# A change to a kernel

A Trainium2 kernel in Tile. Each change is traced through the code before it is run; then its result is given, and at the end why.

## The inputs

From the reference program:

~~~python
D_MODEL = 1024
BATCH = 1
SEQ = 512
DEPTH = 1
GRID_W = 64
CTX_LEN = 256
N_MIX_GROUPS = 4
D_GROUP = D_MODEL // N_MIX_GROUPS
D_MIX = N_MIX_GROUPS * D_GROUP
A_HEADS = 4
A_QK = 32
A_V = D_GROUP // A_HEADS
Q_BLOCK = 128
ROPE_BASE = 10000.0
B_HEADS = 4
B_DIM = D_GROUP // B_HEADS
WIN_R = 8
WIN_C = 16
POOL_SIZES = (2, 4, 8, 16)
POOL_CH = D_GROUP // len(POOL_SIZES)
HY_CH = D_GROUP
HY_ORDER = 2
HY_SHORT = 3
HY_BANDS = 16
HY_EMB = 1 + 2 * HY_BANDS
HY_HIDDEN = 64
HY_SIN_FREQ = 1.0
HY_MIN_DECAY = math.log(1e-2) / 1.5
HY_MAX_DECAY = math.log(1e-2) / 0.3
D_IN = 2 * A_HEADS * 2 * A_QK + A_HEADS * A_V + 3 * B_HEADS * B_DIM + D_GROUP + (HY_ORDER + 1) * HY_CH
N_EXPERTS = 16
N_EXPERT_GROUPS = 4
TOPK_GROUPS = 1
TOP_K = 2
D_EXPERT = 512
EPS = 1e-6
F32 = jnp.float32
DEPTH_2 = 2
N_META = 16
BLOCK = 128
META_PAD = BLOCK - N_META
RMS_EPS = 1e-6
NEG_INF = -1e30
LRU_WIDTH = D_MODEL // 2
LRU_HEADS = 8
LRU_BLOCK_W = LRU_WIDTH // LRU_HEADS
CONV_W = 4
LRU_C = 8.0
def setup_inputs(seed=0):
    out = dict(first_inputs(seed))
    for name, value in second_inputs(seed + 1).items():
        if name != "x":
            out[name + "_2"] = value
    return out
def setup_inputs(seed=0):
    import zlib
    import numpy as np
    out = dict(_drawn_inputs(seed))
    spreads = {}
    factors = {'a_lambda': 8.0,
     'b_rpb': 8.0,
     'mix_norm_ab_2': 3.708,
     'lru_b_a_2': 44.077,
     'lru_b_i_2': 32.54,
     'q_norm_2': 8.0,
     'k_norm_2': 8.0,
     'attn_sinks_2': 200.0,
     'mix_norm_ret_2': 75.863,
     'lru_conv_b_2': 4.927,
     'ffn_norm_2': 8.0}
    for name, (base, spread) in spreads.items():
        noise = np.random.default_rng([zlib.crc32(name.encode()), seed]).standard_normal(out[name].shape)
        drawn = base * np.exp(spread * noise) if base else spread * noise
        out[name] = jnp.asarray(drawn.astype(out[name].dtype))
    for name, factor in factors.items():
        out[name] = (out[name] * factor).astype(out[name].dtype)
    return out
~~~

## The kernel

This version passes the check below. Parts that the changes do not touch are left out, as marked.

~~~python
import itertools
import math
from contextlib import ExitStack
import numpy as np
import concourse.bass as bass
import concourse.tile as tile
from concourse import mybir
P = 128
def f32(a):
    return np.ascontiguousarray(a, dtype=np.float32)
SMALLS = [("ada_b", 48), ("n1g", 8), ("n2g", 8), ("fing", 8), ("pscale", 2), ("hsw", 18), ("hsb", 6),
          ("hskip", 4), ("subln", 1), ("fb1", 1), ("fb2", 1), ("rb", 16), ("alam", 128), ("mnab", 8),
          ("ffng", 16), ("mnret", 8), ("cw", 16), ("cb", 4), ("ba", 4), ("bi", 4), ("lam", 4), ("qn", 1),
          ("kn", 1), ("sinks", 8)]
OFF, _o = {}, 0
for _n, _w in SMALLS:
    OFF[_n] = (_o, _o + _w)
    _o += _w
NSM = _o
NT = 528
SWA_ORDER = [0, 4, 1, 5, 2, 6, 3, 7]
def cols(v, n):
    return np.asarray(v).reshape(n, P).T
def bc(v):
    v = np.asarray(v).reshape(-1)
    return np.broadcast_to(v[None], (P, v.size))
def chunks(w, width):
    w = np.asarray(w)
    k, m = w.shape
    kt = k // P
    return w.reshape(kt, P, m // width, width).transpose(2, 1, 0, 3).reshape(m // width, P, kt * width)
def host_layout(I):
    I = {k: np.asarray(v) for k, v in I.items()}
    d = {}
    sm = {
# ... lines 36 to 40 left out
        "subln": np.tile(I["a_subln_g"][0], 2)[:, None], "fb1": np.tile(I["hy_f_b1"][0], 2)[:, None],
        "fb2": np.tile(I["hy_f_b2"][0], 2)[:, None], "rb": bc(I["router_b"]), "alam": bc(I["a_lambda"][0]),
# ... lines 43 to 47 left out
        "lam": cols(I["lru_lambda_2"][0], 4), "qn": np.tile(I["q_norm_2"][0], 2)[:, None],
        "kn": np.tile(I["k_norm_2"][0], 2)[:, None], "sinks": bc(I["attn_sinks_2"][0]),
# ... lines 50 to 69 left out
    T = np.zeros((2, 64, 4, 16, 64), np.float32)
# ... lines 71 to 106 left out
    for l in range(2):
        W = I["ffn_w_gu_2"][l]
        gg, uu = chunks(W[:, :2816], P), chunks(W[:, 2816:], P)
        gu.append(np.stack([gg, uu], axis=1))
        D = I["ffn_w_down_2"][l].reshape(2, 11, P, 8, P).transpose(0, 3, 2, 1, 4).reshape(16, P, 11 * P)
# ... lines 112 to 115 left out
def rope_tab(npos, rot, theta):
    half = rot // 2
    inv = np.power(np.float32(theta), -np.arange(half, dtype=np.float32) / np.float32(half)).astype(np.float32)
    ang = (np.arange(npos, dtype=np.float32)[:, None] * inv[None]).astype(np.float32).astype(np.float64)
    return np.cos(ang), np.sin(ang)
def consts():
# ... lines 122 to 124 left out
    U = np.triu(np.ones((P, P)), 1)
    PA = np.zeros((P, P))
# ... lines 127 to 134 left out
    maskB = np.tile(np.where(inw, 0.0, -1e30), (2, 1))
# ... lines 136 to 142 left out
    cand_e = np.broadcast_to(np.tile(np.arange(16), 3)[None], (P, 48))
    cand_q = np.broadcast_to(np.repeat(np.arange(1, 4), 16)[None], (P, 48))
    tok = np.arange(P)[:, None] + 128 * np.arange(4)[None]
    PB = np.zeros((P, P))
# ... lines 147 to 180 left out
    co = np.tile(np.concatenate([co, co]), (4, 1))
    si = np.tile(np.concatenate([si, si]), (4, 1))
# ... lines 183 to 187 left out
    L = 512
# ... lines 189 to 198 left out
    C, S = np.cos(fa), -np.sin(fa)
# ... lines 200 to 204 left out
    CN = C[:, :128].copy()
# ... lines 206 to 223 left out
    C2, S2 = np.tile(C2, (2, 1)), np.tile(S2, (2, 1))
# ... lines 225 to 227 left out
    T = np.zeros((4, P, NT))
# ... lines 229 to 243 left out
AF = mybir.ActivationFunctionType
ALU = mybir.AluOpType
X = mybir.AxisListType.X
PSUM = bass.MemoryType.PSUM
DRAM = bass.MemoryType.DRAM
EPS = 1e-6
class Bld:
    def __init__(self, tc, A, coff):
        self.tc, self.nc, self.A, self.coff = tc, tc.nc, A, coff
        self.n = 0
    def nm(self, s):
        self.n += 1
        return f"{s}_{self.n}"
    def t(self, pool, shape, dt=F32, tag=None, bufs=None):
        kw = {}
        if bufs is not None:
            kw["bufs"] = bufs
        return pool.tile(shape, dt, name=self.nm(tag or "t"), tag=tag, **kw)
    def split(self, hi, lo, src, lo_eng=None, hi_eng=None):
        nc = self.nc
        if hi_eng is None:
            nc.scalar.copy(hi, src)
        else:
            hi_eng.tensor_copy(hi, src)
        (lo_eng or nc.vector).tensor_tensor(lo, src, hi.bitcast(F32), op=ALU.subtract)
    def mm3(self, out, terms):
        nc = self.nc
        n = len(terms)
        for i, (lh, ll, rh, rl) in enumerate(terms):
            nc.tensor.matmul(out, lh, rh, start=i == 0, stop=False)
            nc.tensor.matmul(out, lh, rl, start=False, stop=False)
            nc.tensor.matmul(out, ll, rh, start=False, stop=i == n - 1)
    def rsqrt_small(self, pool, ssq, n, inv_n, eps=EPS):
        nc = self.nc
        v = self.t(pool, [P, n], tag="rs_v", bufs=2)
        nc.vector.tensor_scalar(v, ssq, inv_n, eps, op0=ALU.mult, op1=ALU.add)
        r = self.t(pool, [P, n], tag="rs_r", bufs=4)
        nc.gpsimd.tensor_tensor(r, v, self.mhalf[:, :n], op=ALU.pow)
        return r
def load_split(b, ring, src, width=1024, lo_eng=None, raw=None):
    nc = b.nc
    if raw is None:
        raw = b.t(ring, [P, b.ringw], tag="raw")
    hi = b.t(ring, [P, b.ringw], F32R, tag="whi", bufs=b.ringhl)
    lo = b.t(ring, [P, b.ringw], F32R, tag="wlo", bufs=b.ringhl)
    nc.sync.dma_start(raw[:, :width], src)
    b.split(hi[:, :width], lo[:, :width], raw[:, :width], lo_eng=lo_eng)
    return hi, lo
def block1_start(b, pool, ps):
    nc, tc, A = b.nc, b.tc, b.A
    sm, ident = b.smv, b.ident
    V, S_, G, T_ = nc.vector, nc.scalar, nc.gpsimd, nc.tensor
# ... lines 296 to 301 left out
    SC, SH = b.t(pool, [P, 8, 2], tag="SC"), b.t(pool, [P, 8, 2], tag="SH")
# ... lines 303 to 346 left out
def hyena_small(b, pool, ps):
    nc, A = b.nc, b.A
    sm = b.smv
    V, S_, G, T_ = nc.vector, nc.scalar, nc.gpsimd, nc.tensor
# ... lines 351 to 362 left out
    MAGIC = 1.5 * 2.0 ** 23
    PI_LO = 2 * math.pi - 6.28125
    for w, src, dst, bias in ((w1, zT, h1, "fb1"), (w2, h1, h2[0:64], "fb2")):
# ... lines 366 to 374 left out
        S_.activation(dst, xs, AF.Sin)
    sF = [b.t(p_, [P, 4, 512], F32R, tag=t_) for p_, t_ in ((b.mixp, "mixAB"), (b.mixp, "xs"))]
    dF = [b.t(pool, [P, 4, 512], F32R, tag=f"dF{i}") for i in range(2)]
    for t_ in range(4):
        h3 = b.t(pool, [P, 4, 256], tag="h3")
        for o in range(2):
            p_ = fm()
            T_.matmul(p_, h2[:, 128 * t_:128 * t_ + 128], w3[:, 512 * o:512 * o + 512], start=True, stop=True)
            dc = dec[:, t_:t_ + 1, :].broadcast_to([P, 2, 256])
            V.tensor_tensor(h3[:, 2 * o:2 * o + 2], p_.rearrange("p (a n) -> p a n", a=2), dc, op=ALU.mult)
        if t_ == 0:
            sqa = b.t(pool, [P, 4, 256], tag="fsa")
            S_.activation(sqa, h3, AF.Square)
# ... lines 388 to 393 left out
        s3, e3 = s_.rearrange("p (o n) -> p o n", o=2), e_.rearrange("p (o n) -> p o n", o=2)
        if t_ == 0:
            V.scalar_tensor_tensor(s3, hv[:, :, 1], b.c0("m0"), hv[:, :, 0], op0=ALU.mult, op1=ALU.add)
        else:
            G.tensor_tensor(s3, hv[:, :, 1], hv[:, :, 0], op=ALU.add)
        V.tensor_tensor(e3, hv[:, :, 0], hv[:, :, 1], op=ALU.subtract)
        b.split(sF[0][:, t_], sF[1][:, t_], s_)
        b.split(dF[0][:, t_], dF[1][:, t_], e_)
    return sF, dF, sqa
def hyena_spectra(b, pool, ps, sF, dF, sqa):
    nc, A = b.nc, b.A
    V, S_, T_ = nc.vector, nc.scalar, nc.tensor
# ... lines 406 to 409 left out
    R = b.t(pool, [P, 512], tag="fR")
    S_.activation(R, pn, AF.Sqrt, bias=b.eps)
    V.reciprocal(R, R)
    K = b.Kd = b.t(b.dram, [2, 4, P, 768], tag="Kd")
    wf = b.c0("wf")
    def put(p_, f, at):
        o = b.t(pool, [P, 512], tag="fout", bufs=2)
        V.scalar_tensor_tensor(o, p_, wf[:, f:f + 1], R, op0=ALU.mult, op1=ALU.mult)
        for a in at:
            nc.scalar.dma_start(K[:, f, :, 256 * a:256 * a + 256].rearrange("o p n -> p o n"),
                                o.rearrange("p (o n) -> p o n", o=2))
    for m, (src, dst) in enumerate(((sF, (0, 2)), (dF, (1,)))):
        w = []
        for kk in range(2):
            raw = b.t(b.ring, [P, 1024], tag="raw")
            nc.sync.dma_start(raw, A["dft"][2 * m + kk])
            tags = [["h3", "fsq", "fsa", "dec"][2 * kk + i] if m == 0 else "xin" for i in range(2)]
            hl = [b.t(pool, [P, 1024], F32R, tag=t_, bufs=6 if m else 1) for t_ in tags]
            b.split(hl[0], hl[1], raw)
            w.append(hl)
# ... lines 430 to 444 left out
def ada_rest(b):
    nc, A = b.nc, b.A
    mod = b.mod = b.t(b.pers1, [P, 32], tag="mod")
    cb = b.t(b.mixp, [P, 1024], tag="mixP")
    nc.sync.dma_start(cb, A["cc"][0:1, :].broadcast_to([P, 1024]))
    nc.scalar.activation(cb, cb, AF.Silu)
    raw = b.t(b.mixp, [P, 2, 1024], tag="mixAB")
    for k in range(32):
        w = raw[:, k % 2]
        nc.sync.dma_start(w, A["ada"][k])
        nc.vector.scalar_tensor_tensor(w, w, 1.0, cb, op0=ALU.mult, op1=ALU.mult, accum_out=mod[:, k:k + 1])
    nc.vector.tensor_tensor(mod, mod, b.smv("ada_b", 16, 32), op=ALU.add)
def fm(b, w, src, n):
    ps = b.mm()
    hi, lo = w
    b.mm3(ps[:, :n], [(hi[:, 128 * k:128 * k + 128], lo[:, 128 * k:128 * k + 128], src[0][:, k], src[1][:, k])
                      for k in range(8)])
    return ps
def tm(b, g, vh, vl):
    T_ = b.nc.tensor
# ... lines 465 to 483 left out
BSEQ = ("c",0,1,2,"c","c",3)
class Attn:
    def __init__(self, b, pool):
        self.b, self.pool = b, pool
    def softmax_e(self, ps):
        b, nc, pool = self.b, self.b.nc, self.pool
        m = b.t(pool, [P, 1], tag="m", bufs=4)
        nc.vector.tensor_reduce(m, ps[:, :768], axis=X, op=ALU.max, negate=True)
        e = b.t(pool, [P, 768], tag="e", bufs=4)
        s = b.t(pool, [P, 1], tag="s", bufs=6)
        nc.scalar.activation(e, ps[:, :768], AF.Exp, bias=m, accum_out=s)
        return e, s
    def tiles(self):
        b, pool = self.b, self.pool
        return ([b.t(pool, [P, 3, 256], F32R, tag="ath", bufs=3) for _ in range(2)],
                [b.t(pool, [P, 3, 256], F32R, tag="atl", bufs=3) for _ in range(2)])
    def put(self, a, ath, atl, qi):
        b = self.b
        for k2 in range(2):
            ps = b.tp()
            for j in range(3):
                k = 3 * k2 + j
                b.nc.tensor.transpose(ps[:, 128 * j:128 * j + 128], a[:, 128 * k:128 * k + 128], b.ident)
            src = ps[:, :384].rearrange("p (k q) -> p k q", k=3)
            d = slice(128 * qi, 128 * qi + 128)
            b.split(ath[k2][:, :, d], atl[k2][:, :, d], src)
    def av(self, v, pair, ath, atl):
        b = self.b
        ps = b.at()
        b.mm3(ps[:, :256], [(v[0][:, k, 128 * pair:128 * pair + 128], v[1][:, k, 128 * pair:128 * pair + 128],
                             ath[k // 3][:, k % 3, :], atl[k // 3][:, k % 3, :]) for k in range(6)])
        return ps
def block1_mix(b, dbg):
    nc, tc, A = b.nc, b.tc, b.A
    c0, sm, ident, pp = b.c0, b.smv, b.ident, b.pers1
    V, S_, G, T_ = nc.vector, nc.scalar, nc.gpsimd, nc.tensor
    ring = b.ring
    rest, outer = ExitStack(), ExitStack()
    hlp = rest.enter_context(tc.tile_pool(name="hl", bufs=1, side="right", reuse_waits="tile"))
    b.hl = hl = [b.t(hlp, [P, 8, 512], F32R, tag=f"hl{i}") for i in range(2)]
    hcx = ExitStack()
    hcp = hcx.enter_context(tc.tile_pool(name="hc", bufs=1, side="right", reuse_waits="tile"))
    b.hc = hc = [b.t(hcp, [P, 8, 256], F32R, tag=f"hc{i}") for i in range(2)]
    with tc.tile_pool(name="start", bufs=1, reuse_waits="tile") as pool, \
            tc.tile_pool(name="psS", bufs=1, space=PSUM, reuse_waits="tile") as ps:
        block1_start(b, pool, ps)
    psB = outer.enter_context(tc.tile_pool(name="psB", bufs=1, space=PSUM, reuse_waits="tile"))
    b.sc = lambda: b.t(psB, [P, 1024], tag="sc", bufs=2)
    b.at = b.tp = lambda: b.t(psB, [P, 512], tag="tp", bufs=2)
    resB = outer.enter_context(tc.tile_pool(name="resB", bufs=1, reuse_waits="tile"))
    shared = outer.enter_context(tc.tile_pool(name="attn", bufs=1, reuse_waits="tile"))
    at = Attn(b, shared)
    a1x, a2x = ExitStack(), ExitStack()
    a1 = a1x.enter_context(tc.tile_pool(name="attnA", bufs=1, reuse_waits="tile"))
    ropeA = b.t(a1, [P, 2, 512], tag="rope")
    nc.sync.dma_start(ropeA, A["ropeA"].rearrange("p (a n) -> p a n", a=2))
    def rope_q(ps, scale):
        u = b.t(a1, [P, 528], tag="ru")[:, :512]
        S_.activation(u, ps, AF.Copy, scale=scale)
        a = b.t(a1, [P, 528], tag="ra")[:, :512]
        V.scalar_tensor_tensor(a, ps, scale, ropeA[:, 0], op0=ALU.mult, op1=ALU.mult)
        p2 = b.at()
        T_.matmul(p2, c0("PA"), u, start=True, stop=True)
        s = b.t(a1, [P, 528], tag="rsn")[:, :512]
        V.tensor_tensor(s, p2, ropeA[:, 1], op=ALU.mult)
        G.tensor_tensor(a, a, s, op=ALU.add)
        return a
    def q_A(g):
        qr = rope_q(fm(b, load_split(b, ring, A["w_fm"][g], lo_eng=G), hl, 512), 32.0 ** -0.5)
        if g == 0:
            q = [b.t(a1, [P, 512], F32R, tag=f"qA{i}") for i in range(2)]
        else:
            q = [b.t(resB, [P, 2, 512], F32R, tag=f"qB{i}")[:, 0] for i in range(2)]
        b.split(q[0], q[1], qr)
        return q
# ... lines 559 to 584 left out
    a2 = a2x.enter_context(tc.tile_pool(name="attnA2", bufs=1, reuse_waits="tile"))
# ... lines 586 to 599 left out
    for g in range(2):
# ... lines 601 to 641 left out
        ps = b.at()
        T_.matmul(ps, c0("blk"), sq, start=True, stop=True)
        R = b.t(a1, [P, 528], tag="ra")[:, :512]
        S_.activation(R, ps, AF.Sqrt, bias=b.eps)
# ... lines 646 to 649 left out
        ps = fm(b, load_split(b, ring, A["w_fm"][10 + j], lo_eng=G), hl, 512)
        o = xs[:, j]
        w = lambda i: sm("hsw", 6 * i + j)
        S_.activation(o, ps, AF.Identity, bias=sm("hsb", j), scale=w(1))
# ... lines 654 to 657 left out
        ps = fm(b, load_split(b, ring, A["w_fm"][4 + g], lo_eng=G), hl, 512)
# ... lines 659 to 665 left out
    bp = bpx.enter_context(tc.tile_pool(name="attnB", bufs=1, reuse_waits="tile"))
# ... lines 667 to 698 left out
    with tc.tile_pool(name="conv", bufs=1, side="right", reuse_waits="tile") as pool:
# ... lines 700 to 707 left out
def pool_mix(b, pool, mixP):
    nc, A = b.nc, b.A
    S_, G = nc.scalar, nc.gpsimd
# ... lines 711 to 714 left out
        ps = fm(b, load_split(b, b.ring, A["w_fm"][8 + i]), b.hl, 512)
# ... lines 716 to 733 left out
def pool_out(b, pw, mixP):
    for i in range(2):
        ps = b.mm()
        b.nc.tensor.matmul(ps, pw[:, 128 * i:128 * i + 128], mixP[:, i], start=True, stop=True)
        b.nc.scalar.activation(mixP[:, i], ps, AF.Copy, scale=b.smv("pscale", i))
def hyena_conv(b, pool, xs):
    nc, tc, A = b.nc, b.tc, b.A
    sm, ident = b.smv, b.ident
    V, S_, G, T_ = nc.vector, nc.scalar, nc.gpsimd, nc.tensor
    CS = []
    for m in range(2):
        d = b.t(pool, [P, 2, 4, 512], F32R, tag=f"CS{m}")
        for kk in range(2):
            raw = b.t(b.ring, [P, 1024], tag="raw")
            nc.sync.dma_start(raw, A["dft"][2 * m + kk])
            r2 = raw.rearrange("p (a n) -> p a n", a=2)
            b.split(d[:, 0, 2 * kk:2 * kk + 2], d[:, 1, 2 * kk:2 * kk + 2], r2)
        CS.append(d)
    raw = b.t(b.ring, [P, 1024], tag="raw")
    nc.sync.dma_start(raw, A["dft"][4])
    FM = b.t(pool, [P, 2, 1024], F32R, tag="FM")
    b.split(FM[:, 0], FM[:, 1], raw)
    yield
    def longconv(src, order):
        vt = [b.t(pool, [P, 4, 256], F32R, tag=f"vt{i}") for i in range(2)]
        for t_ in range(4):
            ps = b.mm()
            for i in range(2):
                T_.transpose(ps[:, 128 * i:128 * i + 128], src[i][:, 128 * t_:128 * t_ + 128], ident)
            b.split(vt[0][:, t_], vt[1][:, t_], ps[:, :256])
        Y = [b.t(pool, [P, 4, 512], F32R, tag=f"Y{i}") for i in range(2)]
        for f in range(4):
            Kt = b.t(pool, [P, 768], tag="Kt", bufs=2)
            nc.sync.dma_start(Kt, b.Kd[order, f])
            ps = b.mm()
            for m in range(2):
                def lh(i, k):
                    if m == 1 and f == 0:
                        return FM[:, i, 128 * k:128 * k + 128]
                    return CS[m][:, i, k, 128 * f:128 * f + 128]
                b.mm3(ps[:, 256 * m:256 * m + 256], [(lh(0, k), lh(1, k), vt[0][:, k], vt[1][:, k]) for k in range(4)])
            t1, t2 = b.t(pool, [P, 512], tag="ct1", bufs=2), b.t(pool, [P, 512], tag="ct2")
            V.tensor_tensor(t1, ps, Kt[:, 0:512], op=ALU.mult)
            V.tensor_tensor(t2, ps, Kt[:, 256:768], op=ALU.mult)
            G.tensor_tensor(t1[:, :256], t1[:, :256], t1[:, 256:], op=ALU.subtract)
            G.tensor_tensor(t1[:, 256:], t2[:, :256], t2[:, 256:], op=ALU.add)
            b.split(Y[0][:, f], Y[1][:, f], t1)
        out = []
        for i in range(2):
            ps = b.mm()
            terms = []
            for m in range(2):
                for f in range(4):
                    r = [FM[:, j, 512:] if (m == 1 and f == 0) else CS[m][:, j, f] for j in range(2)]
                    w = slice(256 * m + 128 * i, 256 * m + 128 * i + 128)
                    terms.append((Y[0][:, f, w], Y[1][:, f, w], r[0], r[1]))
            b.mm3(ps, terms)
            t1 = b.t(pool, [P, 512], tag="ct1", bufs=2)
            V.scalar_tensor_tensor(t1, src[i], sm("hskip", 2 * order + i), ps, op0=ALU.mult, op1=ALU.add)
            out.append(t1)
        return out
    y = longconv([xs[:, 4], xs[:, 5]], 0)
    for i in range(2):
        G.tensor_tensor(xs[:, i], xs[:, i], y[i], op=ALU.mult)
    yield
    y = longconv([xs[:, 0], xs[:, 1]], 1)
    for i in range(2):
        G.tensor_tensor(xs[:, 2 + i], xs[:, 2 + i], y[i], op=ALU.mult)
RAW2, HL2 = 14, 5
ZAT = 4
SPARE = 6
def gather(b, x, gid):
    b.nc.gpsimd.indirect_dma_start(out=x, out_offset=None, in_=b.hl2d, in_offset=bass.IndirectOffsetOnAxis(ap=gid, axis=0),
                                   bounds_check=511, oob_is_err=False)
    return x
def block1_out(b, x2p, dbg):
    nc, tc, A = b.nc, b.tc, b.A
    c0, sm, ident, pp = b.c0, b.smv, b.ident, b.pers1
    V, S_, G, T_ = nc.vector, nc.scalar, nc.gpsimd, nc.tensor
    b.hl2d = b.t(b.dram, [512, 1024], tag="hl2d")
    b.yd = b.t(b.dram, [1024, 1024], tag="yd")
    b.tab = b.t(b.dram, [8192, 2], I32, tag="tab")
    with ExitStack() as es:
        pool = es.enter_context(tc.tile_pool(name="wo", bufs=1, reuse_waits="tile"))
        ps = es.enter_context(tc.tile_pool(name="psW", bufs=1, space=PSUM, reuse_waits="tile"))
        mm = lambda: b.t(ps, [P, 512], tag="wmm", bufs=2)
        sp = lambda: b.t(ps, [P, 512], tag="wsm", bufs=2)
        tp = lambda: b.t(ps, [P, 512], tag="wtp", bufs=2)
        mx = [None] * 8
        for ks, src, (lp, tag) in (((4, 5), [b.mixP[:, 0], b.mixP[:, 1]], (pool, "ml")), ((6, 7), b.mixH, (b.mixp, "mixP")),
                                   ((0, 1, 2, 3), [b.mixAB[:, k] for k in range(4)], (b.mixp, "xs"))):
            ml = b.t(lp, [P, len(ks), 512], F32R, tag=tag)
            for i, k in enumerate(ks):
                mx[k] = (b.t(pool, [P, 512], F32R, tag=f"mx{k}"), ml[:, i])
                b.split(*mx[k], src[i])
        xl2 = b.xl2 = b.t(x2p, [P, 8, 512], tag="xl2")
        zt = b.t(pool, [P, 64, 2], I32, tag="zt")
        G.memset(zt[:, :, 0], 4096)
        G.memset(zt[:, :, 1], 0)
        nc.gpsimd.dma_start(b.tab.rearrange("(p n) o -> p (n o)", p=P), zt.rearrange("p n o -> p (n o)"))
        ent = b.t(pool, [P, 4, 2, 2], I32, tag="ent")
        nc.gpsimd.dma_start(ent[:, :, :, 0], A["tokid"].rearrange("p (t j) -> p t j", j=2))
        rw = b.t(pool, [P, P], tag="rw")
        nc.gpsimd.dma_start(rw, A["rw"])
        g1, sh2, g2 = b.mod[:, 0:8], b.mod[:, 8:16], b.mod[:, 24:32]
        b.g2 = g2
        A2 = b.t(pool, [P, 8], tag="A2")
        V.scalar_tensor_tensor(A2, b.mod[:, 16:24], 1.0, sm("n2g"), op0=ALU.add, op1=ALU.mult)
        cps = sp()
        shrow = b.t(pool, [P, 1024], tag="shrow")
        for h in range(2):
            p2 = tp()
            for k in range(4 * h, 4 * h + 4):
                sb = b.t(pool, [P, P], tag="shb", bufs=4)
                V.tensor_scalar(sb, b.ones, sh2[:, k:k + 1], None, op0=ALU.mult)
                T_.matmul(cps[:, :16], sb, rw[:, 16 * k:16 * k + 16], start=k == 0, stop=k == 7)
                T_.matmul(p2[:, 128 * (k % 4):128 * (k % 4) + 128], sb, ident, start=True, stop=True)
            S_.copy(shrow[:, 512 * h:512 * h + 512], p2)
        c16 = b.t(pool, [P, 16], tag="c16")
        S_.copy(c16, cps[:, :16])
        io = b.t(pool, [P, P], tag="io")
        V.tensor_tensor_scan(io, b.ones, b.ones, -1.0, op0=ALU.mult, op1=ALU.add)
        val = b.t(pool, [P, 4, 2, 3], tag="val")
        for e in range(2):
            V.tensor_scalar(val[:, :, e, 0], c0("tok"), -4096.0, None, op0=ALU.add)
        z = b.t(pool, [P, 512], tag="z")
        G.memset(z, 0.0)
        u = b.t(pool, [P, 8, 512], tag="uT")
        ssq = b.t(pool, [P, 512], tag="ssq")
        lgp = b.t(ps, [P, 512], tag="lgp")
        for f in range(8):
            w = load_split(b, b.ring, A["w_out"][f])
            p_ = mm()
            b.mm3(p_, [(w[0][:, 128 * k:128 * k + 128], w[1][:, 128 * k:128 * k + 128], mx[k][0], mx[k][1])
                       for k in (4, 5, 6, 7, 0, 1, 2, 3)])
            xr = b.t(pool, [P, 512], tag="xr", bufs=3)
            nc.scalar.dma_start(xr, A["xT"][f])
            V.scalar_tensor_tensor(xl2[:, f], p_, g1[:, f:f + 1], xr, op0=ALU.mult, op1=ALU.add)
            S_.activation(u[:, f], xl2[:, f], AF.Copy, scale=A2[:, f:f + 1])
            T_.matmul(lgp[:16], rw[:, 16 * f:16 * f + 16], u[:, f], start=f == 0, stop=f == 7)
            if f == 0:
# ... lines 875 to 908 left out
        for t in range(4):
            for h in range(2):
                p2 = (tp, mm)[h]()
                hs = slice(512 * h, 512 * h + 512)
                r = hr[:, t, hs] if t < 2 else b.t(pool, [P, 512], tag=f"mx{2 * t + h}")
                for j in range(4):
                    T_.transpose(p2[:, 128 * j:128 * j + 128], u[:, 4 * h + j, 128 * t:128 * t + 128], ident)
                with tc.issue_after(ex.ins):
                    S_.activation(r, p2, AF.Copy, scale=r4[:, t:t + 1])
                G.tensor_tensor(r, r, shrow[:, hs], op=ALU.add)
                nc.sync.dma_start(b.hl2d[128 * t:128 * t + 128, hs], r)
        red(s, e, ALU.add)
        V.reciprocal(s, s)
# ... lines 922 to 975 left out
        for e in range(2):
# ... lines 977 to 979 left out
            for t in range(4):
                D = b.t(pool, [P, P], tag="shb", bufs=4)
# ... lines 982 to 1016 left out
def block1_moe(b, dbg):
    nc, tc, A = b.nc, b.tc, b.A
    c0, sm, ident, pp = b.c0, b.smv, b.ident, b.pers1
    V, S_, G, T_ = nc.vector, nc.scalar, nc.gpsimd, nc.tensor
    def expert(pool, ps, xe, gid, ent, weights, keep=None, halves=False):
# ... lines 1022 to 1030 left out
        for i in range(8):
# ... lines 1032 to 1039 left out
            if i in (0, 1, 4):
                yield
        hs = b.t(pool, [P, 512], tag="hs", bufs=2)
        S_.activation(hs, hh[0], AF.Silu)
        V.tensor_tensor(hs, hs, hh[1], op=ALU.mult)
        yield
        p2 = b.t(ps, [P, 512], tag="tp", bufs=2)
        for j in range(4):
            T_.transpose(p2[:, 128 * j:128 * j + 128], hs[:, 128 * j:128 * j + 128], ident)
        th, tl = b.t(pool, [P, 4, P], F32R, tag="th", bufs=2), b.t(pool, [P, 4, P], F32R, tag="tlo", bufs=2)
        b.split(th, tl, p2.rearrange("p (a n) -> p a n", a=4))
        yield
        acc = [b.t(ps, [P, 512], tag="y", bufs=2) for _ in range(2)]
        def product(k, w, h):
            for x_, w_ in ((th, w[0]), (th, w[1]), (tl, w[0])):
                for h_ in h:
                    T_.matmul(acc[h_], x_[:, k], w_[:, 512 * h_:512 * h_ + 512], start=k == 0 and x_ is th and w_ is w[0],
                              stop=k == 3 and x_ is tl)
# ... lines 1058 to 1066 left out
        if keep is None:
            y = b.t(pool, [P, 1024], tag="yo", bufs=2)
            for h in range(2):
                S_.activation(y[:, 512 * h:512 * h + 512], acc[h], AF.Copy, scale=g)
# ... lines 1071 to 1073 left out
            return
        yh, yl, oh = keep()
        gf = b.t(b.x2p, [P, 1], tag="gf", bufs=2)
        G.tensor_copy(gf, gid)
        G.tensor_scalar(oh, b.tok1, gf, None, op0=ALU.is_equal)
        for h in range(2):
            hs_ = slice(512 * h, 512 * h + 512)
            S_.activation(yh[:, hs_], acc[h], AF.Copy, scale=g)
            V.scalar_tensor_tensor(yl[:, hs_], acc[h], g, yh[:, hs_].bitcast(F32), op0=ALU.mult, op1=ALU.subtract)
        yield
    def run(jobs, between=None):
        now = None
        for job in itertools.chain(jobs, [None]):
            nxt = job and job()
            if nxt is None and between:
                between()
            for n in (now, nxt, now, nxt, now, nxt, now):
                if n:
                    next(n)
            now = nxt
    def collect(ys, y1, ps):
        for t in range(4):
            for j, y in enumerate((ys[t], y1[t % 2])):
                nc.sync.dma_start(y, b.yd[512 * j + 128 * t:512 * j + 128 * t + 128])
            (V if t % 2 else G).tensor_tensor(ys[t], ys[t], y1[t % 2], op=ALU.add)
        for f in range(8):
            p2 = b.t(ps, [P, 512], tag="tp", bufs=2)
            for t in range(4):
                T_.transpose(p2[:, 128 * t:128 * t + 128], ys[t][:, 128 * f:128 * f + 128], ident)
            V.scalar_tensor_tensor(b.xl2[:, f], p2, b.g2[:, f:f + 1], b.xl2[:, f], op0=ALU.mult, op1=ALU.add)
    def fetch_ids(gid, code):
        f = b.t(b.pers1, [P, 16], I32, tag="gidf", bufs=2)[:, :gid.shape[1]]
        G.tensor_scalar(f, code, 512.0, -512.0, op0=ALU.is_ge, op1=ALU.mult)
        G.tensor_tensor(gid, f, code, op=ALU.add)
    def extra(pool, ps, xe, j, raw, keep=None):
        sj = b.t(pool, [P, 48], tag="x_s", bufs=2)
        V.scalar_tensor_tensor(sj, b.pos, float(j + 1), b.fl, op0=ALU.is_equal, op1=ALU.mult)
        eq = b.t(pool, [P, 2], tag="x_eq", bufs=2)
        jk = b.t(pool, [P, 48], tag="x_j", bufs=2)
        V.scalar_tensor_tensor(jk, sj, 1.0, c0("cand_e"), op0=ALU.mult, op1=ALU.mult, accum_out=eq[:, 0:1])
        V.scalar_tensor_tensor(jk, sj, 1.0, c0("cand_q"), op0=ALU.mult, op1=ALU.mult, accum_out=eq[:, 1:2])
        a = b.t(pool, [P, 1], tag="x_a", bufs=2)
        V.scalar_tensor_tensor(a, c0("pcol"), 16.0, eq[:, 0:1], op0=ALU.mult, op1=ALU.add)
        ri = b.t(pool, [P, 1], I32, tag="x_ri", bufs=2)
        V.scalar_tensor_tensor(ri, eq[:, 1:2], 2048.0, a, op0=ALU.mult, op1=ALU.add)
        wb = b.t(pool, [P, 1], tag="x_wb", bufs=2)
        V.scalar_tensor_tensor(wb, eq[:, 0:1], 1536.0, c0("pcol"), op0=ALU.mult, op1=ALU.add)
        wi = b.t(pool, [P, 12], I32, tag="x_wi", bufs=2)
        V.tensor_scalar(wi, c0("io16")[:, :12], 128.0, wb, op0=ALU.mult, op1=ALU.add)
        ent = b.t(pool, [P, 2], I32, tag="x_ids", bufs=2)
        G.indirect_dma_start(out=ent, out_offset=None, in_=b.tab, in_offset=bass.IndirectOffsetOnAxis(ap=ri, axis=0))
        gid = b.t(pool, [P, 1], I32, tag="x_gid", bufs=2)
        fetch_ids(gid, ent[:, 0:1])
        def weights(c):
            w = raw()
            hi = b.t(ring, [P, b.ringw], F32R, tag="whi", bufs=b.ringhl)
            lo = b.t(ring, [P, b.ringw], F32R, tag="wlo", bufs=b.ringhl)
            G.indirect_dma_start(out=w, out_offset=None, in_=A["moe"],
                                 in_offset=bass.IndirectOffsetOnAxis(ap=wi[:, c:c + 1], axis=0))
            b.split(hi, lo, w)
            return hi, lo
        return expert(pool, ps, gather(b, xe, gid), gid, ent, weights, keep)
    ring = b.ring2
    with ExitStack() as ph:
        pool = ph.enter_context(tc.tile_pool(name="moe", bufs=1, reuse_waits="tile"))
        ps = ph.enter_context(tc.tile_pool(name="psM", bufs=2, space=PSUM, reuse_waits="tile"))
        b.tok1 = b.t(pool, [P, 512], tag="tok1")
        V.tensor_tensor_scan(b.tok1, b.ones[:, 0:1].broadcast_to([P, 512]), b.ones[:, 0:1].broadcast_to([P, 512]), -1.0,
                             op0=ALU.mult, op1=ALU.add)
        ents = b.t(pool, [P, 16, 2], I32, tag="ents")
        nc.gpsimd.dma_start(ents, b.tab[0:2048].rearrange("(p e) o -> p e o", e=16))
        gids = b.t(pool, [P, 16], I32, tag="gids")
        fetch_ids(gids, ents[:, :, 0])
        xs = b.t(b.mixp, [P, 3, 1024], tag="xs")
        mixP = b.t(b.mixp, [P, 1024], tag="mixP")
        spare = lambda: b.t(pool, [P, 1024], tag="sp", bufs=SPARE)
        fromring = lambda: b.t(ring, [P, b.ringw], tag="raw")
        slots = itertools.cycle([fromring] * RAW2 + [lambda: mixP, lambda: xs[:, 0], lambda: xs[:, 1], lambda: xs[:, 2]]
                                + [spare] * SPARE)
        raw = lambda: next(slots)()
        moe = A["moe"].rearrange("(e c p) n -> e c p n", c=12, p=P)
        job = lambda e: (gids[:, e:e + 1], ents[:, e])
        def plain(e, i):
            gid, ent = (b.gid01[e], b.ent01[e]) if e < 2 else job(e)
            xe = b.hr[:, i % 2]
            if e > 1:
                gather(b, xe, gid)
            return expert(pool, ps, xe, gid, ent, lambda c: load_split(b, ring, moe[e, c], lo_eng=G if e and c % 3 == 2 else None,
                                                                       raw=raw()))
        with tc.manual_schedule(engines={mybir.EngineType.PE}):
            run([lambda e=e: plain(e, e) for e in range(8)] + [lambda: extra(pool, ps, b.hr[:, 0], 0, raw)]
                + [lambda e=e: plain(e, e + 1) for e in range(8, 14)])
        early = {}
        for i, place_ in enumerate([spare] * SPARE + [fromring] * RAW2 + [lambda: mixP]):
            early[i] = place_()
            nc.sync.dma_start(early[i], moe[14 + i // 12, i % 12])
        for e in (14, 15):
            gather(b, b.hr[:, e % 2], job(e)[0])
        n = nc.values_load(b.nex[0:1, 0:1], min_val=0, max_val=7)
        with tc.If(n > 1):
            two = itertools.cycle([xs[:, 0], xs[:, 1]])
            for j in range(1, 7):
                kept = [b.t(pool, [P, 1024], F32R, tag="yo", bufs=2) for _ in range(2)] + [b.t(pool, [P, 512], F32R, tag="hs", bufs=2)]
                for _ in extra(pool, ps, xs[:, 2], j, lambda: next(two), lambda: kept):
                    pass
                for f in range(8):
                    place(b, b.t(ps, [P, 512], tag="gu", bufs=4), f, [kept])
        def last(e):
            def weights(c):
                i = 12 * (e - 14) + c
                if i in early:
                    hi, lo = [b.t(ring, [P, b.ringw], F32R, tag=t_, bufs=b.ringhl) for t_ in ("whi", "wlo")]
                    b.split(hi, lo, early[i], lo_eng=G if c % 3 == 2 else None)
                    return hi, lo
                return load_split(b, ring, moe[e, c])
            return expert(pool, ps, b.hr[:, e % 2], *job(e), weights, lambda: keep(e), e == 15)
        def keep(e):
            if e == 14:
                y = b.t(b.mixp, [P, 3, 1024], F32R, tag="xs")
                ohs.extend([y[:, 2, :512], y[:, 2, 512:]])
            else:
                y = b.t(b.mixp, [P, 2, 1024], F32R, tag="mixAB")
            kept.append((y[:, 0], y[:, 1], ohs[e - 14]))
            return kept[-1]
        kept, ohs = [], []
        with tc.manual_schedule(engines={mybir.EngineType.PE}):
            run([lambda e=e: last(e) for e in (14, 15)],
                lambda: collect([spare() for _ in range(4)], [spare() for _ in range(2)], ps))
            for f in range(8):
                place(b, b.t(ps, [P, 512], tag="tp", bufs=2), f, kept)
def place(b, ps, f, kept):
    fs = slice(128 * f, 128 * f + 128)
    ys = [(y, oh) for yh, yl, oh in kept for y in (yh, yl)]
    for i, (y, oh) in enumerate(ys):
        b.nc.tensor.matmul(ps, y[:, fs], oh, start=i == 0, stop=i == len(ys) - 1)
    b.nc.vector.scalar_tensor_tensor(b.xl2[:, f], ps, b.g2[:, f:f + 1], b.xl2[:, f], op0=ALU.mult, op1=ALU.add)
def block1(b, es, dbg):
    tc = b.tc
    b.dram = es.enter_context(tc.tile_pool(name="dram", bufs=1, space=DRAM))
    right = ExitStack()
    b.pers1 = right.enter_context(tc.tile_pool(name="pers1", bufs=1, side="right", reuse_waits="tile"))
    with ExitStack() as ph:
        b.mixp = ph.enter_context(tc.tile_pool(name="mixp", bufs=1, reuse_waits="tile"))
        b.ringw, b.ringhl = 1024, 2
        with tc.tile_pool(name="psA", bufs=1, space=PSUM) as psA, tc.tile_pool(name="ring1", bufs=3) as b.ring:
            b.mm = lambda: b.t(psA, [P, 512], tag="mm", bufs=2)
            block1_mix(b, dbg)
        x2p = b.x2p = right.enter_context(tc.tile_pool(name="xl2p", bufs=1, side="right", reuse_waits="tile"))
        with tc.tile_pool(name="ring2", bufs=RAW2, side="right", reuse_waits="tile") as b.ring2:
            b.ring, b.ringhl = b.ring2, HL2
            block1_out(b, x2p, dbg)
            block1_moe(b, dbg)
            ph.close()
    b.x2c = right
HV = ((0, 264), (264, 528))
class Blk2:
    def __init__(self, b, ring, xp, ps):
        self.b, self.nc, self.tc, self.ring, self.xp, self.ps = b, b.nc, b.tc, ring, xp, ps
        self.acc = self.cyc(*range(8))
    def tmp(self, i):
        return self.b.t(self.xp, [P, NT], tag=f"xt{i}", bufs=2 - i)
    def bank(self, i):
        return self.b.t(self.ps, [P, 512], tag=f"p{i}")
    def cyc(self, *banks):
        it = itertools.cycle(banks)
        return lambda: self.bank(next(it))
    def norm(self, gain, cuts):
        b, nc = self.b, self.nc
        pool = self.xp
        o0, o1 = cuts[0][0], cuts[-1][1]
        n = o1 - o0
        h = b.hT
        out = [b.t(pool, [P, 8, n], F32R, tag=f"x{i}") for i in range(2)]
        R = b.t(pool, [P, n], tag="xR")
        a = self.tmp(1)[:, :n]
        for f in range(8):
            g, hf = gain[:, f:f + 1], h[:, f, o0:o1]
            nc.scalar.activation(out[0][:, f], hf, AF.Copy, scale=g)
            nc.vector.scalar_tensor_tensor(out[1][:, f], hf, g, out[0][:, f].bitcast(F32), op0=ALU.mult, op1=ALU.subtract)
            if f == 0:
                nc.scalar.activation(a, hf, AF.Square)
            else:
                s = self.tmp(0)[:, :n]
                nc.scalar.activation(s, hf, AF.Square)
                nc.gpsimd.tensor_tensor(a, a, s, op=ALU.add)
        for c0, c1 in cuts:
            ps = self.acc()
            nc.tensor.matmul(ps[:, :c1 - c0], b.ones, a[:, c0 - o0:c1 - o0], start=True, stop=True)
            nc.scalar.activation(R[:, c0 - o0:c1 - o0], ps[:, :c1 - c0], AF.Sqrt, bias=b.eps, scale=1 / 1024)
        nc.vector.reciprocal(R, R)
        return out, R
    def first(self, x3, step):
        b, nc = self.b, self.nc
        V, S_, G, T_ = nc.vector, nc.scalar, nc.gpsimd, nc.tensor
        h, fing, mnab = b.hT, b.smv("fing"), b.smv("mnab")
        bank = self.cyc(4, 5)
        out = [b.t(self.xp, [P, 8, NT], F32R, tag=f"x{i}") for i in range(2)]
        self.x = out
        R = b.t(self.xp, [P, NT], tag="xR")
        with self.tc.tile_pool(name="first", bufs=1, reuse_waits="tile") as pool:
# ... lines 1274 to 1329 left out
    def lin_step(self, k, ws, x, accs, nk=8):
        ks = slice(128 * k, 128 * k + 128)
        for w, acc in zip(ws, accs):
            for wi, xi in ((0, 0), (0, 1), (1, 0)):
                for a, (c0, c1) in zip(acc, HV):
                    self.nc.tensor.matmul(a[:, :c1 - c0], w[wi][:, ks], x[xi][:, k, c0:c1],
                                          start=k == 0 and wi == 0 and xi == 0, stop=k == nk - 1 and wi == 1)
    def lin(self, w, x, cuts, nk=8, o=0, acc=None):
        nc = self.nc
        acc = [(acc or self.acc)() for _ in cuts]
        for k in range(nk):
            ks = slice(128 * k, 128 * k + 128)
            for wi, xi in ((0, 0), (0, 1), (1, 0)):
                for a, (c0, c1) in zip(acc, cuts):
                    nc.tensor.matmul(a[:, :c1 - c0], w[wi][:, ks], x[xi][:, k, c0 - o:c1 - o],
                                     start=k == 0 and wi == 0 and xi == 0, stop=k == nk - 1 and wi == 1)
        return acc
    def lin2(self, w, x, cuts, o):
        nc = self.nc
        acc = [self.acc() for _ in cuts]
        for k in range(11):
            ww, kk = (w[0], k) if k < 6 else (w[1], k - 6)
            ks = slice(128 * kk, 128 * kk + 128)
            for wi, xi in ((0, 0), (0, 1), (1, 0)):
                for a, (c0, c1) in zip(acc, cuts):
                    nc.tensor.matmul(a[:, :c1 - c0], ww[wi][:, ks], x[xi][:, k, c0 - o:c1 - o],
                                     start=k == 0 and wi == 0 and xi == 0, stop=k == 10 and wi == 1)
        return acc
def swiglu(B, layer, cuts):
    b, nc, tc = B.b, B.nc, B.tc
    A = b.A
    o = cuts[0][0]
    n = cuts[-1][1] - o
    with ExitStack() as es:
        pool = es.enter_context(tc.tile_pool(name=f"ffn{layer}", bufs=1, reuse_waits="tile"))
# ... lines 1365 to 1407 left out
def lru(B, pool, x, R, mixh, mixl, lin, gate):
    b, nc, A = B.b, B.nc, B.b.A
    sm = b.smv
    V, S_, G, T_ = nc.vector, nc.scalar, nc.gpsimd, nc.tensor
# ... lines 1412 to 1462 left out
def swa_in(B, pool, x, R, pre, lin, pn, sw, step):
    b, nc, A = B.b, B.nc, B.b.A
    c0, sm, ident = b.c0, b.smv, b.ident
    V, S_, G, T_ = nc.vector, nc.scalar, nc.gpsimd, nc.tensor
# ... lines 1467 to 1475 left out
        ps = pre[t] if t < len(pre) else B.lin(load_split(b, B.ring, A["ab_in"][7 + t]), x, HV, acc=lin)
# ... lines 1477 to 1494 left out
    ps = sw()
# ... lines 1496 to 1498 left out
    ps = sw()
# ... lines 1500 to 1525 left out
def swa(B, pool, qkv, mixh, mixl, sw, st, so):
    b, nc = B.b, B.nc
    c0, sm, ident = b.c0, b.smv, b.ident
    V, S_, G, T_ = nc.vector, nc.scalar, nc.gpsimd, nc.tensor
# ... lines 1530 to 1572 left out
    for j in range(4):
        q2 = [b.t(pool, [P, NT], F32R, tag=f"qt{i}") for i in range(2)]
        b.split(q2[0], q2[1], u[1 + j])
        for g in range(2):
            o, hd = 64 * g, j + 4 * g
            pt = b.t(pool, [P, 1024], tag="pt", bufs=2)
            pmt = b.t(pool, [16, 512], tag="pmt", bufs=2)
            m4, s4, e4 = [b.t(pool, [P, 4], tag=t_, bufs=2) for t_ in ("wm_", "ws_", "we_")]
            pes = []
            for n in range(4):
# ... lines 1583 to 1618 left out
LRU_AT = (1, 3, 5, 7)
def mixer_ab(B, dbg):
    b, nc, tc = B.b, B.nc, B.tc
    A = b.A
# ... lines 1623 to 1628 left out
    with ExitStack() as es:
        pool = es.enter_context(tc.tile_pool(name="ab", bufs=1, reuse_waits="tile"))
# ... lines 1631 to 1633 left out
        def step():
            if next(n) in LRU_AT:
                next(lg)
# ... lines 1637 to 1645 left out
LV = ((16, 528),)
def mixer_ret(B, dbg):
    b, nc, tc = B.b, B.nc, B.tc
    A = b.A
    sm, ident = b.smv, b.ident
    V, S_, G, T_ = nc.vector, nc.scalar, nc.gpsimd, nc.tensor
    with ExitStack() as es:
        pool = es.enter_context(tc.tile_pool(name="ret", bufs=1, reuse_waits="tile"))
# ... lines 1654 to 1662 left out
        ps = B.acc()
# ... lines 1664 to 1671 left out
        for hh in range(2):
            yh, yl = [b.t(pool, [P, 8, 512], F32R, tag=f"ry{i}") for i in range(2)]
            for h2 in range(2):
                h = 2 * hh + h2
# ... lines 1676 to 1679 left out
                def rot(j0, cuts, scale, dst, off):
                    p1 = B.lin(load_split(b, B.ring, A["ret_qk"][j0]), x, cuts)
                    p2 = B.lin(load_split(b, B.ring, A["ret_qk"][j0 + 1]), x, cuts)
                    for a1, a2, (c0, c1) in zip(p1, p2, cuts):
                        w = c1 - c0
                        for i, (u, v, op) in enumerate(((a1, a2, ALU.subtract), (a2, a1, ALU.add))):
                            s1, s2 = B.tmp(0), B.tmp(1)
                            V.scalar_tensor_tensor(s1[:, :w], u[:, :w], scale, rp[:, 0, c0:c1], op0=ALU.mult, op1=ALU.mult)
                            V.scalar_tensor_tensor(s2[:, :w], v[:, :w], scale, rp[:, 1, c0:c1], op0=ALU.mult, op1=ALU.mult)
                            G.tensor_tensor(s1[:, :w], s1[:, :w], s2[:, :w], op=op)
                            b.split(dst[0][:, i, c0 + off:c1 + off], dst[1][:, i, c0 + off:c1 + off], s1[:, :w])
# ... lines 1691 to 1751 left out
                R = b.t(pool, [P, 512], tag="rR")
                S_.activation(R, ps, AF.Sqrt, bias=b.eps, scale=1 / 512)
                V.reciprocal(R, R)
                for vt in range(4):
# ... lines 1756 to 1760 left out
                    V.tensor_tensor(s1, s1, os_[vt], op=ALU.mult)
                    b.split(yh[:, 4 * h2 + vt], yl[:, 4 * h2 + vt], s1)
            for f in range(8):
                w = load_split(b, B.ring, A["ret_out"][8 * hh + f])
                a = B.lin(w, (yh, yl), LV, o=16)[0]
                V.tensor_tensor(b.hT[:, f, 16:], b.hT[:, f, 16:], a, op=ALU.add)
FV = ((16, 528),)
def block2(b, out, dbg):
    nc, tc = b.nc, b.tc
    with tc.tile_pool(name="hres", bufs=1, reuse_waits="tile") as hp, \
            tc.tile_pool(name="x", bufs=1, reuse_waits="tile") as xp, \
            tc.tile_pool(name="ring3", bufs=3, reuse_waits="tile") as ring, \
            tc.tile_pool(name="ps2", bufs=1, space=PSUM, reuse_waits="tile") as ps:
        b.ring, b.ringw, b.ringhl = ring, 1024, 3
        b.hT = b.t(hp, [P, 8, NT], tag="hT")
        B = Blk2(b, ring, xp, ps)
        def dump(n):
            if dbg is not None and n in dbg:
                nc.sync.dma_start(dbg[n].rearrange("(f p) n -> p f n", p=P), b.hT)
# ... lines 1780 to 1788 left out
def build(tc, A, coff, out, dbg=None):
    nc = tc.nc
    b = Bld(tc, A, coff)
    with ExitStack() as es:
        pp = b.persist = es.enter_context(tc.tile_pool(name="persist", bufs=1))
# ... lines 1794 to 1807 left out
def kernel(**inputs):
# ... lines 1809 to 1813 left out
    A = {n: nc.dram_tensor(f"in_{n}", a.shape, mybir.dt.from_np(a.dtype), kind="ExternalInput").ap()
         for n, a in arrays.items()}
    out = nc.dram_tensor("out_0_dram", (1024, 512), F32, kind="ExternalOutput").ap()
# ... lines 1817 to 1821 left out
~~~

## The check

Each version is built for the chip and then run in the instruction-level simulator with its race detector on. The run must end, and the outputs must be finite and agree with the reference within bounds. A version can fail by a data race, a semaphore race, a deadlock, NaN or inf, wrong values, a read of memory that it has not written, or a refusal by the build. The simulator fills memory that was never written with NaN and refuses most reads of bytes that still belong to an earlier tile. Tile gives a tile its slot at its first write; tiles of one tag take their slots in the order in which the code first writes them, while other ready work may be reordered; a deadlock over slots is found when the kernel is built.

## Change 1, to the kernel above

~~~diff
--- before.py
+++ after.py
@@ -801,7 +801,7 @@
         G.tensor_tensor(xs[:, 2 + i], xs[:, 2 + i], y[i], op=ALU.mult)
 RAW2, HL2 = 14, 5
 ZAT = 4
-SPARE = 6
+SPARE = 4
 def gather(b, x, gid):
     b.nc.gpsimd.indirect_dma_start(out=x, out_offset=None, in_=b.hl2d, in_offset=bass.IndirectOffsetOnAxis(ap=gid, axis=0),
                                    bounds_check=511, oob_is_err=False)
@@ -1173,7 +1173,7 @@
         with tc.If(n > 1):
             two = itertools.cycle([xs[:, 0], xs[:, 1]])
             for j in range(1, 7):
-                kept = [b.t(pool, [P, 1024], F32R, tag="yo", bufs=2) for _ in range(2)] + [b.t(pool, [P, 512], F32R, tag="hs", bufs=2)]
+                kept = [b.t(pool, [P, 1024], F32R, tag=t_) for t_ in ("yh", "yl")] + [b.t(pool, [P, 512], F32R, tag="hs", bufs=2)]
                 for _ in extra(pool, ps, xs[:, 2], j, lambda: next(two), lambda: kept):
                     pass
                 for f in range(8):
@@ -1198,7 +1198,7 @@
         kept, ohs = [], []
         with tc.manual_schedule(engines={mybir.EngineType.PE}):
             run([lambda e=e: last(e) for e in (14, 15)],
-                lambda: collect([spare() for _ in range(4)], [spare() for _ in range(2)], ps))
+                lambda: collect([spare() for _ in range(4)], [b.t(pool, [P, 1024], tag=t_) for t_ in ("yh", "yl")], ps))
             for f in range(8):
                 place(b, b.t(ps, [P, 512], tag="tp", bufs=2), f, kept)
 def place(b, ps, f, kept):
~~~

### Trace

1. Hunks, in order.
 - `SPARE = 4`: the `sp` tag of pool `moe` goes from six to four slots of [P,1024] fp32. The `slots` cycle, `early` and `collect` all follow it.
 - In the `If`, `kept[0]` and `kept[1]` move from tag `yo` (bufs=2) to tags `yh` and `yl`, F32R, pool default bufs=1. The third tile stays in `hs`.
 - `collect` receives four `spare()` tiles plus new fp32 `yh` and `yl` tiles, where six spares served before.

2. Space. A [P,1024] 4-byte tile takes 4096 bytes per partition. Before: 6 × 4096 = 24576 in `sp`. After: 4 × 4096 + 2 × 4096 = 24576. `yo` remains, since `expert` still uses it when `keep is None`. The total does not move. Parts of `expert` are left out, so any use of these tags there is unseen.

3. `slots` cycle. Length was 14+4+6 = 24 and is now 14+4+4 = 22. Calls of `raw()`: 8×12 + 12 + 6×12 = 180, taking twelve weights per expert. Trip 0 takes a ring tile, trip 14 `mixP`, trips 15 to 17 `xs[:, 0..2]`, trip 18 the first spare, trip 22 a ring tile again. The final calls 176 to 179 take ring tiles. Each use is a DMA write followed by the split's two reads. A fixed tile such as `mixP` comes round 22 uses later, and its overwrite carries a tracked dependency on those reads. Nothing relies on 24.

4. `early`. Entries: spares i=0..3, ring i=4..17, `mixP` i=18, so 19 instead of 21. Does a reader assume 21? `last` tests `if i in early`, so i=19..23 (expert 15, c=7..11) go through `load_split(b, ring, moe[e, c])`. The address `moe[14 + i // 12, i % 12]` for i=18 is `moe[15, 6]`, and `last(15)` with c=6 computes i=18. The indices agree.

5. Can the five late loads deadlock on the 14 `raw` slots? All 14 are held by early 4..17. The late loads need five of these slots, and each comes free once its early tile has been split. In `run`, expert 14 gets three steps, then four interleaved with three of expert 15, and is finished before the last round. Their splits do not depend on a later raw tile. The `If` uses `two` (xs[:,0], xs[:,1]) as raw buffers, so it asks for no `raw` slot. Closed.

6. Is `mixP` disturbed between its early load and expert 15's c=6? The `If` touches only `xs` of `mixp`. `keep(14)` writes tag `xs`, `keep(15)` writes `mixAB`. Neither is `mixP`.

7. `If` loop with one slot each. At j=1, `keep()` returns the kept tiles, `yh` is written by ScalarE, `yl` by VectorE, and the eight `place` calls read both. At j=2 `yh` waits for j=1's matmuls, which depend on nothing in j=2. Formerly two `yo` slots held two tiles per trip, which was the same depth. At j=6 the same holds. `hs` order is untouched. The unpacking `yh, yl, oh = keep()` still gets three tiles, and the F32R dtype still matches the matmul against the F32R `oh`.

8. `collect`. It runs when `nxt is None`, before expert 15's last four steps. Its four `sp` tiles replace early 0..3, all expert 14 weights already split. `y1` has length two, used as `y1[t % 2]`: t=0 and t=2 write `yh`, t=1 and t=3 `yl`. The t=2 DMA overwrites what the t=0 add on GpSimd read, a tracked dependency on the same tile. Destinations are [P,1024] fp32, matching 128 rows of `b.yd`. GpSimd and VectorE adds read SBUF only.

9. `yh` crosses the `If`. If the branch runs, `collect`'s DMA must follow the last `place` matmul reads. Both are tiles of one tag with one slot, so the release of j=6's tile orders it. If skipped, the slot has no live reader in this pool. Tags `hs`, `whi` and `wlo` are likewise used inside the branch and again in `last`, with releases derived from their accessors. `keep(e)` takes its tiles from `b.mixp`, so nothing else alive in the tail holds `yh`.

10. Read before write: each `y1` tile is DMA-filled before its add, and each `kept` tile is fully written as two 512-wide halves before `place`. No unwritten bytes are read, and the arithmetic is unchanged.

11. Weighing: no fault found. The riskiest new access is `collect`'s DMA into `yh` after the conditional block, closed by the single slot of that tag and the tile release. The forecast is a pass.

Verdict before the run: it passes the check (chance of passing: 88 in 100).

### Result

The version passed the check.

## Why change 1 passed

A near version deadlocked:

~~~text
DeadlockException: Deadlock detected!
Tile sp_2090_9132 (needed by I-9142, InstDMACopy from kernel.py::1097) is waiting for a slot of tag 'sp' of pool 'moe' (bufs=4); all of that tag's slots are held by sp_2088_9130, sp_2089_9131, sp_2092_9134, sp_2093_9135.
Tile whi_2113_9247 (needed by I-9250, InstTensorCopy from kernel.py::265) is waiting for a slot of tag 'whi' of pool 'ring2' (bufs=5); all of that tag's slots are held by whi_2102_9196, whi_2104_9206, whi_2106_9216, whi_2108_9226, whi_2110_9236.
If the tiles on a line above must be live at the same time, raise bufs= for their tag or give some of them another tag.
  line 1817, in kernel: with tile.TileContext(nc) as tc:
~~~

From that version to this one:

~~~diff
--- before.py
+++ after.py
@@ -1199,5 +1199,5 @@
         with tc.manual_schedule(engines={mybir.EngineType.PE}):
             run([lambda e=e: last(e) for e in (14, 15)],
-                lambda: collect([spare() for _ in range(4)], [spare() for _ in range(2)], ps))
+                lambda: collect([spare() for _ in range(4)], [b.t(pool, [P, 1024], tag=t_) for t_ in ("yh", "yl")], ps))
             for f in range(8):
                 place(b, b.t(ps, [P, 512], tag="tp", bufs=2), f, kept)
~~~

With `SPARE = 4`, `collect` is where this could most easily have broken. Its four `ys` tiles all stay live until the transposes, because every `f` reads `ys[t]` for all four `t`. They fill the four `sp` slots. The line `[b.t(pool, [P, 1024], tag=t_) for t_ in ("yh", "yl")]` puts `y1` under two other tags.

The near version drew `y1` from `spare()` as well. The list order makes sp_2088 to sp_2091 likely `ys[0..3]`, and sp_2092 and sp_2093 likely `y1[0..1]`. At t=0 and t=1 the first writes go to `ys[0]`, `y1[0]`, `ys[1]`, `y1[1]`, exactly the four holders in the message. At t=2 `ys[2]` (sp_2090) needs a fifth slot. `y1[0]` cannot be released, since `y1[t % 2]` is used again at t=2 in an add that needs `ys[2]`. The blocked `whi` tile is likely the consequence: later PE work stands behind `collect`'s transposes under `manual_schedule`.

Now the first writes of `ys` find four slots once the splits of early 0..3 have read them. Each `y1` tile owns its slot, which the `If` branch's tile of that tag has released after its `place` reads. The message supplies the slot rule, and the code supplies the lifetimes.

On a chip. No chip run of this version is shown, and a pass in the simulator leaves that open.

The trace in hindsight. The forecast was right. Step 8 decided it, with four `sp` tiles for `ys` and `y1` in `yh` and `yl`; step 9 closed the share with the `If`. It did not spell out that two more spares would have blocked `ys[2]`. Step 10 is loose in one phrase: `yh` and `yl` are written as two 512-wide halves, while the third kept tile, `oh`, is [P,512] and is written by one `G.tensor_scalar`. The recount agrees: cycle 14+4+4 = 22, early 4+14+1 = 19, five late loads (i=19 to 23), and 15 × 12 = 180 raw calls. The twelve weights per expert and the contents of each step rest on left-out lines of `expert`, which steps 3 and 5 used without saying so there. The pass settles for the checker the `raw` slot doubt of step 5. It also shows that the build found no deadlock in the reuse across the `If`, but whether the simulated run took that branch is not shown.

To carry over. When a tag's `bufs` is cut, count the tiles of that tag that are live together at each user, and include handles used again in a later trip, such as `y1[t % 2]`, up to their last use.
